# A change to a kernel

A Trainium2 kernel in raw Bass. Each change is traced through the code before it is run; then its result is given, and at the end why.

## The inputs

From the reference program:

~~~python
D_MODEL = 1024
BATCH = 1
SEQ = 256
DEPTH = 2
RET_HEADS = 8
RET_DK = 64
RET_DV = D_MODEL // RET_HEADS
RET_CHUNK = 128
RET_ROPE_BASE = 10000.0
ATT_HD = 64
ATT_HEADS = D_MODEL // ATT_HD
ATT_KV_HEADS = 4
WINDOW = 128
ATT_BLOCK = 128
ROPE_DIMS = ATT_HD // 4
ROPE_THETA = 500000.0
PEER_HEADS = 8
PEER_NKEYS = 128
PEER_EXPERTS = PEER_NKEYS * PEER_NKEYS
PEER_QDIM = 256
PEER_TOPK = 16
PEER_CHUNK = 128
EPS = 1e-6
NEG_INF = -1e30
kernel_name = "hybrid_retention_swa_peer_adaln"
_drawn_inputs = setup_inputs
def setup_inputs(seed: int = 0) -> dict:
    key = jax.random.key(seed)
    ks = jax.random.split(key, 18)
    D = D_MODEL
    in_w = 2 * RET_HEADS * RET_DK + 2 * RET_HEADS * RET_DV + ATT_HEADS * ATT_HD + 2 * ATT_KV_HEADS * ATT_HD + 2 * D
    nrm = jax.random.normal
    x = nrm(ks[0], (BATCH, SEQ, D), jnp.float32)
    c = nrm(ks[1], (BATCH, D), jnp.float32)
    positions = (jnp.arange(SEQ, dtype=jnp.int32)[None, :]
                 + jax.random.randint(ks[2], (BATCH, 1), 0, 1024, dtype=jnp.int32))
    ada_w = nrm(ks[3], (DEPTH, D, 6 * D), jnp.float32) * (0.2 * D ** -0.5)
    ada_b = nrm(ks[4], (DEPTH, 6 * D), jnp.float32) * 0.1
    norm1_g = 1.0 + 0.05 * nrm(ks[5], (DEPTH, D), jnp.float32)
    norm2_g = 1.0 + 0.05 * nrm(ks[6], (DEPTH, D), jnp.float32)
    w_in = nrm(ks[7], (DEPTH, D, in_w), jnp.float32) * D ** -0.5
    ret_gn_g = 1.0 + 0.05 * nrm(ks[8], (DEPTH, RET_HEADS * RET_DV), jnp.float32)
    sinks = 0.5 * nrm(ks[9], (DEPTH, ATT_HEADS), jnp.float32)
    w_out = nrm(ks[10], (DEPTH, D, D), jnp.float32) * D ** -0.5
    peer_wq = nrm(ks[11], (DEPTH, D, PEER_HEADS * PEER_QDIM), jnp.float32) * D ** -0.5
    peer_k1 = nrm(ks[12], (DEPTH, PEER_HEADS, PEER_NKEYS, PEER_QDIM // 2), jnp.float32) * (PEER_QDIM // 2) ** -0.5
    peer_k2 = nrm(ks[13], (DEPTH, PEER_HEADS, PEER_NKEYS, PEER_QDIM // 2), jnp.float32) * (PEER_QDIM // 2) ** -0.5
    peer_u = nrm(ks[14], (DEPTH, PEER_EXPERTS, D), jnp.float32) * D ** -0.5
    peer_v = nrm(ks[15], (DEPTH, PEER_EXPERTS, D), jnp.float32) * PEER_HEADS ** -0.5
    final_g = 1.0 + 0.05 * nrm(ks[16], (D,), jnp.float32)
    return {"x": x, "c": c, "positions": positions, "ada_w": ada_w, "ada_b": ada_b,
            "norm1_g": norm1_g, "norm2_g": norm2_g, "w_in": w_in, "ret_gn_g": ret_gn_g,
            "sinks": sinks, "w_out": w_out, "peer_wq": peer_wq, "peer_k1": peer_k1,
            "peer_k2": peer_k2, "peer_u": peer_u, "peer_v": peer_v, "final_g": final_g}
def setup_inputs(seed=0):
    import zlib
    import numpy as np
    out = dict(_drawn_inputs(seed))
    spreads = {}
    factors = {'norm1_g': 5.647, 'norm2_g': 5.557, 'ret_gn_g': 8.0, 'sinks': 32.762}
    for name, (base, spread) in spreads.items():
        noise = np.random.default_rng([zlib.crc32(name.encode()), seed]).standard_normal(out[name].shape)
        drawn = base * np.exp(spread * noise) if base else spread * noise
        out[name] = __import__('jax').numpy.asarray(drawn.astype(out[name].dtype))
    for name, factor in factors.items():
        out[name] = (out[name] * factor).astype(out[name].dtype)
    return out
~~~

## The kernel

This version passes the check below. Parts that the changes do not touch are left out, as marked.

~~~python
from contextlib import ExitStack
import concourse.bass as bass
import concourse.mybir as mybir
import numpy as np
F32 = mybir.dt.float32
F32R = mybir.dt.float32r
F16 = mybir.dt.float16
I32 = mybir.dt.int32
U32 = mybir.dt.uint32
U16 = mybir.dt.uint16
ALU = mybir.AluOpType
ACT = mybir.ActivationFunctionType
AX_X = mybir.AxisListType.X
ds = bass.ds
P = 128
D = 1024
SEQ = 256
DEPTH = 2
EPS = 1e-6
KC = D // P
TB = SEQ // P
RH, RDK, RDV = 8, 64, 128
AH, AKV, AHD = 16, 4, 64
# ... lines 24 to 26 left out
PH, NKEYS, TOPK = 8, 128, 16
UNITS = TB * PH
REMOVED = -3.0e38
C_RQ, C_RK, C_RV, C_AQ, C_AK, C_AV, C_GB, C_GA, C_RG = 0, 4, 8, 16, 24, 26, 28, 36, 44
V_HALF = 512
N_WIN = 52
N_ROT = 9
GA_RAW = 41
N_WOUT, N_WQ, N_U, N_V = KC, 2 * PH, NKEYS, NKEYS
B_WIN = 0
B_WOUT = B_WIN + N_WIN
B_WQ = B_WOUT + N_WOUT
B_U = B_WQ + N_WQ
B_V = B_U + N_U
N_TOKEN = C_AQ - C_RV + C_GB - C_AV
E_WIN = N_WIN - N_TOKEN
E_WQ, E_U, E_ALL = E_WIN, E_WIN + N_WQ, E_WIN + N_WQ + N_U
N_BLOCKS = B_V + N_V
RING = 4
LONG = 16
N_MOD = 6 * KC
# ... lines 48 to 57 stand in the diff
V_COPIES = 5
# ... lines 59 to 74 left out
W_PJ = 0
W_DS = W_PJ + N_WIN * SEQ
DW = SEQ + P
W_PT0 = W_DS
W_HF = W_DS + RH * DW
# ... lines 80 to 82 left out
W_DECAY = W_SQ + KC * SEQ
W_S0 = W_DECAY
W_PT1 = W_DECAY
W_TRIG = W_DECAY + RH * DW
W_MASK = W_TRIG + 4 * SEQ
W_VTOK = W_MASK + 2 * P
# ... lines 89 to 91 left out
W_QT = 0
W_KT = W_DECAY
# ... lines 94 to 101 stand in the diff
TOK_COPY_AT = N_U1 - 3
M_PROD = N_U1 + 6
N_PROD = N_U - M_PROD
# ... lines 105 to 111 stand in the diff
    return m - (C_AQ - C_RV) * (m >= C_AQ) - (C_GB - C_AV) * (m >= C_GB)
# ... lines 113 to 115 left out
def unit_at(i):
    pair, half, one = i // 4, i // 2 % 2, i % 2
# ... lines 118 to 130 left out
V_SINK = V_ADAB + DEPTH * N_MOD
V_C = V_SINK + DEPTH * AH
V_ALL = V_C + KC
# ... lines 134 to 138 left out
def ge(eng, sem, value):
    if isinstance(value, int) and value <= 0:
        return
    eng.wait_ge(sem, value)
class Steps:
    def __init__(self, eng, sem):
        self.eng, self.sem, self.n, self.shift = eng, sem, 0, 0
# ... lines 146 to 149 left out
    def wait(self, value=None):
# ... lines 151 to 161 left out
def build(nc, x, c, positions, consts, decay, mask, vectors, ada, win, wout, wq, keys, u, v, u_rows, out):
    ctx = ExitStack()
    with ctx:
        def sb(name, shape, dt=F32):
            return ctx.enter_context(nc.sbuf_tensor(name, shape, dt))
        def sem(name):
            return ctx.enter_context(nc.semaphore(name))
        big = sb("big", [P, NKEYS * SEQ])
        xT = sb("xT", [P, KC, SEQ])
        h_both = sb("h_both", [P, 2, KC, SEQ], F32R)
        h_hi, h_lo = h_both[:, 0], h_both[:, 1]
        raw = sb("raw", [P, RING, D])
        w_hi = sb("w_hi", [P, 2, D], F32R)
        w_lo = sb("w_lo", [P, 2, D], F32R)
        p_both = sb("p_both", [P, 2, 2, SEQ], F32R)
        p_hi, p_lo = p_both[:, :, 0], p_both[:, :, 1]
        cond = sb("cond", [P, D])
# ... lines 179 to 182 left out
        vec = sb("vec", [P, V_ALL])
# ... lines 184 to 193 left out
        cond_t = sb("cond_t", [P, KC])
# ... lines 195 to 205 left out
        def words(at, *shape):
            n = int(np.prod(shape))
            ap = big[:, at:at + n]
            if len(shape) == 1:
                return ap
            names = " ".join("abcd"[:len(shape)])
            return ap.rearrange(f"p ({names}) -> p {names}", **dict(zip("abcd", shape)))
        pj = words(W_PJ, N_WIN, SEQ)
# ... lines 214 to 226 left out
        qt = words(W_QT, 2 * PH, SEQ)
# ... lines 228 to 240 left out
        mod_ring2 = words(W_SCORE + D, 2, D)
        rows_in = [t[:].rearrange("p s b n -> p (s b n)")[:, D * a:D * (a + 1)] for t in (hot1, hot2) for a in range(2)]
        u_flat = u_rows
# ... lines 244 to 255 stand in the diff
        mod_in0 = [sem(f"mod_in0{s}") for s in range(MOD_FIRST)]
# ... lines 257 to 263 left out
        x_ready, sq_ready, ssq_ready, root_ready, scaled_x, hhi_ready, h_ready = map(sem, (
# ... lines 265 to 268 left out
        ret_scored, ret_decayed, ret_out, ret_copied = map(sem, ("ret_scored", "ret_decayed", "ret_out", "ret_copied"))
# ... lines 270 to 291 left out
        EV = E_ALL
        bank = lambda b: ps[:, b, :]
        E, M, Y = (0, 1), (2, 3), (4, 5, 6, 7)
# ... lines 295 to 297 left out
        def _(sp):
            def load(src, i, j, base, l):
                n = base + RING * i + j
                ge(sp, lo_ready, n - RING + 1)
                sp.dma_start(raw[:, j, :], src(l, RING * i + j)).then_inc(raw_in[j], 16)
# ... lines 303 to 309 left out
            def swap(l, g):
                c, half = (2 * g, RDK // 2) if g < 4 else (C_AQ + 2 * (g - 4), AHD // 8)
                ge(sp, rotated, N_ROT * l + g - 1)
                sp.wait_ge(out_taken, l * EV + evicted(c + 1) + 1)
                for at in (0, half, RDK, RDK + half):
                    to = at + half if at % RDK == 0 else at - half
                    sp.dma_start(rot_tmp[to:to + half, g % 2], pj[at:at + half, c:c + 2, :]).then_inc(swap_in[g % 2], 16)
            def mods_first(g, which):
                for a in range(2):
                    n = (SH1, SC1)[which] + 2 * g + a
                    s = MOD_GROUP * g + 2 * which + a
                    by_pe = which and g >= PE_GROUP
                    sp.dma_start(mod_first[:, s, :], ada[0, n]).then_inc(scale_in[g] if by_pe else mod_in0[s], 16)
            def win_first(j):
# ... lines 324 to 331 stand in the diff
            win_first(0)
# ... lines 333 to 340 stand in the diff
            mods_first(3, 1)
            win_first(5)
            mods_first(3, 0)
# ... lines 344 to 347 left out
            for l in range(DEPTH):
                base = l * N_BLOCKS
                for q, (count, src) in enumerate(srcs):
# ... lines 351 to 357 stand in the diff
                            for j in range(RING):
                                load(src, 0, j, base, l)
                            sp.wait_ge(block_done, l * N_BLOCKS)
                            sp.wait_ge(row_used, 2 * SP_STEPS * l)
                            for a in range(2):
                                mod_load(MOD_L[l] + a)
# ... lines 364 to 382 stand in the diff
                        for k in range(N_WOUT):
                            load(src, k // RING, k % RING, base, l)
                            mods_behind(B_WOUT + k)
# ... lines 386 to 428 left out
        def _(pool):
# ... lines 430 to 462 left out
        def _(act):
            st = Steps(act, act_step)
            def round_hi(n, j):
                act.wait_ge(raw_in[j], (n - j) * (16 // RING) + 16)
                ge(act, block_done, n - 1)
                nc.scalar.copy(w_hi[:, j % 2, :], raw[:, j, :]).then_inc(hi_ready, 1)
# ... lines 469 to 488 stand in the diff
            def root(q):
                act.wait_ge(ssq_ready, q + 1)
                nc.scalar.activation(rs[:, 0, :], bank(E[1])[:, 0:SEQ], ACT.Abs_reciprocal_sqrt, bias=eps,
                                     scale=1.0 / D).then_inc(root_ready, 1)
            def norm(q, sh, n):
                l = q // 2
# ... lines 495 to 500 stand in the diff
                        round_hi(k, k % RING)
                    act.wait_ge(scaled_x, KC * q + k + 1)
                    nc.scalar.activation(h_hi[:, k, :], hf[:, k, :], ACT.Identity, bias=mod[:, l, sh + k:sh + k + 1]
                                         ).then_inc(hhi_ready, 1)
                    if q == 0 and k % 2:
                        round_hi(k, k % RING)
                    if q == 0 and k == 1:
# ... lines 508 to 514 stand in the diff
                for a in range(KC // 2):
                    nc.scalar.copy(dst[:, 2 * a:2 * a + 2, :], bank(4 + a).rearrange("p (a t) -> p a t", a=2)).then_inc(out_taken, 2)
            for l in range(DEPTH):
                norm(2 * l, SH1, l * N_BLOCKS)
                def copy_v(f):
                    act.wait_ge(block_done, l * N_BLOCKS + C_RV + 4 * (f + 1))
                    for t in range(TB):
                        nc.scalar.copy(vtok[:, t, V_HALF * f:V_HALF * (f + 1)], bank((E, M)[f][t])).then_inc(v_copied, 1)
                def copy_av():
# ... lines 524 to 529 stand in the diff
                                                    ACT.Identity, accum_out=moment[:, 0, 4 * g + i:4 * g + i + 1])
                    last.then_inc(ret_copied, 1)
                def square(g):
                    act.wait_ge(gn_mean, 4 * l + g + 1)
                    for i in range(4 * g, 4 * g + 4):
                        nc.scalar.activation(junk, ro_tok[:, i, :], ACT.Square, bias=moment[:, 1, i:i + 1],
                                             accum_out=moment[:, 2, i:i + 1]).then_inc(gn_sq, 1)
                        act.wait_ge(gn_sq, TB * RH * l + i + 1)
                def normed(g):
                    if g == 0:
                        act.wait_ge(gn_shift, l + 1)
                    for i in range(4 * g, 4 * g + 4):
                        last = nc.scalar.activation(ro_tok[:, i, :], ro_tok[:, i, :], ACT.Identity,
                                                    bias=moment[:, 0, i:i + 1], scale=moment[:, 3, i:i + 1])
                    last.then_inc(gn_normed, 1)
                def scaled(g):
                    act.wait_ge(gn_turned, 4 * l + g + 1)
                    for a in range(2):
                        col = V_GN + KC * l + 2 * g + a
                        last = nc.scalar.activation(
                            ro[:, 2 * g + a, :].rearrange("p (t n) -> p t n", t=TB),
                            bank(6 + g % 2).rearrange("p (t a n) -> p a t n", t=TB, a=2)[:, a], ACT.Copy,
                            scale=vec[:, col:col + 1])
                    last.then_inc(gn_scaled, 1)
# ... lines 554 to 576 left out
                for m in range(N_WIN):
                    n = l * N_BLOCKS + m
# ... lines 579 to 587 stand in the diff
                        nc.scalar.copy(pj[:, m:m + 1, :], bank(E[m % 2])[:, SEQ:2 * SEQ]).then_inc(wide_copied, 1)
                    elif not (C_RV <= m < C_AQ or C_AV <= m < C_GB):
# ... lines 590 to 612 stand in the diff
                        copy_p(0, m - 35)
# ... lines 614 to 620 left out
                    if m in (41, 42):
                        gb = pj[:, C_GB + 4 * (m - 41):C_GB + 4 * (m - 40), :]
                        act.wait_ge(out_taken, l * EV + evicted(GA_RAW))
                        nc.scalar.activation(gb, gb, ACT.Sigmoid).then_inc(gates_in, 1)
# ... lines 625 to 639 left out
                def copy_scores(pair):
                    for g in (2 * pair, 2 * pair + 1):
                        act.wait_ge(score_ready, 8 * l + g + 1)
                        unit = PH * (g % 2) + 2 * pair
                        nc.scalar.copy(score[:, unit:unit + 2, :],
                                       bank(M[g % 2]).rearrange("p (a n) -> p a n", a=2)).then_inc(score_copied, 1)
# ... lines 646 to 657 stand in the diff
                                   ones[:, 0:DENSE // 2].unsqueeze(1).broadcast_to([P, 2 * (hi - lo), DENSE // 2])
# ... lines 659 to 680 left out
                for m in range(N_U):
# ... lines 682 to 707 left out
                    if m in (TOK_COPY_AT, TOK_COPY_AT + 1):
                        half = m - TOK_COPY_AT
# ... lines 710 to 737 left out
        def _(dve):
# ... lines 739 to 741 left out
            def low(n, j):
                dve.wait_ge(hi_ready, n + 1)
                tt(w_lo[:, j % 2, :], raw[:, j, :], w_hi[:, j % 2, :].bitcast(F32), ALU.subtract).then_inc(lo_ready, 1)
            mod_all = mod[:].rearrange("p l n -> p (l n)")
            def mod_block(n, row):
                s = n % 2
                nc.vector.tensor_tensor_reduce(row, row, cond[:], 1.0, 0.0, ALU.mult, ALU.add,
                                               mod_sum[:, s:s + 1]).then_inc(mod_used, 1)
                if s:
# ... lines 751 to 757 stand in the diff
                        dve.wait_ge(pos_in, 16)
# ... lines 759 to 767 left out
                else:
                    ts(sinw, ang, PI_SAFE, -PI_SAFE, ALU.min, ALU.max).then_inc(angles, 1)
# ... lines 770 to 800 left out
            def first_mods(g):
                by_pe = g >= PE_GROUP
                mine = 2 if by_pe else MOD_GROUP
                at = MOD_GROUP * (g % 2)
# ... lines 805 to 820 left out
            def norm(q, gain, sc, sh, n):
# ... lines 822 to 826 left out
                for k in range(KC):
# ... lines 828 to 838 left out
                    if k == LOW_AT and q and q % 2 == 0:
# ... lines 840 to 848 stand in the diff
                    dve.wait_ge(trig_in, 16 * l)
                def rotate(g):
                    a = 0 if g < 4 else 2
                    c = 2 * g if g < 4 else C_AQ + 2 * (g - 4)
                    cosb = trig[:, a:a + 1, :].broadcast_to([P, 2, SEQ])
                    sinb = trig[:, a + 1:a + 2, :].broadcast_to([P, 2, SEQ])
                    x2 = pj[:, c:c + 2, :]
                    uses = (N_ROT + 1 - g % 2) // 2 * l + g // 2 + 1
                    if l == 0:
                        dve.wait_ge(trig_made, 1 if g < 4 else 2)
                    dve.wait_ge(swap_in[g % 2], 16 * SWAPS * uses)
                    st.done(tt(x2, x2, cosb, ALU.mult))
                    tt(rot_tmp[:, g % 2], rot_tmp[:, g % 2], sinb, ALU.mult).then_inc(sin_done, 1)
                    dve.wait_ge(sin_done, N_ROT * l + g + 1)
                    st.wait()
                    tt(x2, x2, rot_tmp[:, g % 2], ALU.add).then_inc(rotated, 1)
                def decayed(h):
                    if h == 0:
                        dve.wait_ge(tables_in, 32 * (l + 1))
                    dve.wait_ge(ret_scored, RH * l + h + 1)
                    tt(ds_t[:, h, :], bank(4 + h % 2)[:, 0:DW], decay_t[:, h, :], ALU.mult).then_inc(ret_decayed, 1)
                def centre(g):
                    dve.wait_ge(ret_copied, 4 * l + g + 1)
                    ts(moment[:, 1, 4 * g:4 * g + 4], moment[:, 0, 4 * g:4 * g + 4], -1.0 / RDV, None, ALU.mult
                       ).then_inc(gn_mean, 1)
# ... lines 874 to 910 left out
                def merge(g):
# ... lines 912 to 914 left out
                    dve.wait_ge(out_taken, l * EV + evicted(C_RG + 2 * g + 1) + 1)
# ... lines 916 to 921 left out
                def merged_lo(g):
                    h2 = slice(2 * g, 2 * g + 2)
                    hi2, lo2 = (h_hi[:, h2, :], h_lo[:, h2, :]) if g else (p_hi[:], p_lo[:])
# ... lines 925 to 932 stand in the diff
                    at = [j for j in range(N_WIN) if wide(l, j)].index(m)
                    dve.wait_ge(wide_copied, at + 1)
                    tt(pj[:, m, :], pj[:, m, :], bank(E[m % 2])[:, 0:SEQ], ALU.add).then_inc(out_taken, 1)
                for m in range(N_WIN):
                    n = l * N_BLOCKS + m
                    if m and wide(l, m - 1):
# ... lines 939 to 955 stand in the diff
                            masked((m - 29) // 4, 2 * ((m - 29) % 4) + j)
# ... lines 957 to 1007 left out
                def unit(at, j):
# ... lines 1009 to 1033 left out
                    if j == 4:
# ... lines 1035 to 1040 left out
                        us.done(tt(pick, pick, idx.unsqueeze(2).broadcast_to([P, 2, TOPK, TOPK]), ALU.mult))
                        us.wait()
# ... lines 1043 to 1055 stand in the diff
                def hot(b):
# ... lines 1057 to 1197 left out
                for k in range(KC):
                    if k < KC - 1:
                        dve.wait_ge(y_done, (KC - 1) * l + k + 1)
                    else:
                        dve.wait_ge(block_done, (l + 1) * N_BLOCKS)
# ... lines 1203 to 1210 left out
        def _(pe):
            mm, turn = nc.tensor.matmul, nc.tensor.transpose
# ... lines 1213 to 1220 stand in the diff
                    if both:
                        mm(bank(E[s]).rearrange("p (a t) -> p a t", a=2), w, h_both[:, :, k, :], start=(k == 0), stop=False,
# ... lines 1223 to 1226 left out
                pe.wait_ge(lo_ready, n + 1)
# ... lines 1228 to 1230 left out
                last.then_inc(block_done, 1)
            def first_scales(g):
                if g == PE_GROUP:
                    pe.wait_ge(cond_t_ready, 1)
                pe.wait_ge(scale_in[g], 16 * 2)
                for a in range(2):
                    for k in range(KC):
# ... lines 1238 to 1263 stand in the diff
            def project_wide(l, m, j, after_wide=True):
                s, n = j % 2, l * N_BLOCKS + B_U + m
                pe.wait_ge(hi_ready, n + 1)
                pe.wait_ge(out_taken, l * EV + E_U + m - 2)
# ... lines 1268 to 1271 left out
                pe.wait_ge(lo_ready, n + 1)
# ... lines 1273 to 1293 left out
            pe.wait_ge(small_in, 16)
# ... lines 1295 to 1301 stand in the diff
                    o = [bank(b) for b in (E, M)[f]]
                    def part(t, c, w, h):
                        return mm(o[t], h[:, 2 * q + c, P * t:P * (t + 1)], w[:, s, V_HALF * c:V_HALF * (c + 1)],
                                  start=(q == 0 and c == 0 and w is w_hi and h is h_hi),
# ... lines 1306 to 1311 stand in the diff
                    pe.wait_ge(lo_ready, n + 1)
# ... lines 1313 to 1315 left out
                    last.then_inc(block_done, 1)
# ... lines 1317 to 1336 left out
                def ret_score(i):
                    pe.wait_ge(rotated, N_ROT * l + (3 if i < 2 else 4))
                    if i:
                        pe.wait_ge(ret_decayed, RH * l + 2 * i)
                    q_, k_ = pj[:, C_RQ + i, :], pj[:, C_RK + i, :]
                    half = [slice(RDK * a, RDK * (a + 1)) for a in range(2)]
                    for a in range(2):
                        mm(bank(4 + a)[:, 0:SEQ], k_[half[a], 0:P], q_[half[a], :], start=True, stop=True)
                    for a in range(2):
                        mm(bank(4 + a)[:, SEQ:DW], k_[half[a], P:SEQ], q_[half[a], P:SEQ], start=True, stop=True
                           ).then_inc(ret_scored, 1)
                def ret_sum(g):
                    pe.wait_ge(v_copied, V_COPIES * l + (2 if g < 2 else 4))
                    pe.wait_ge(ret_decayed, RH * l + 2 * g + 2)
                    if g >= 2:
                        pe.wait_ge(ret_copied, 4 * l + g - 1)
                    for h in (2 * g, 2 * g + 1):
                        o = [bank(6 + g % 2)[:, SEQ * t + RDV * (h % 2):SEQ * t + RDV * (h % 2 + 1)] for t in range(TB)]
                        v_ = [vtok[:, t, RDV * h:RDV * (h + 1)] for t in range(TB)]
                        mm(o[0], ds_t[:, h, 0:P], v_[0], start=True, stop=True)
                        mm(o[1], ds_t[:, h, P:SEQ], v_[0], start=True, stop=False)
                        last = mm(o[1], ds_t[:, h, SEQ:DW], v_[1], start=False, stop=True)
                    last.then_inc(ret_out, 1)
                def turn_ret(g):
                    pe.wait_ge(gn_normed, 4 * l + g + 1)
                    if g < 2:
                        pe.wait_ge(ret_copied, 4 * l + g + 3)
                    else:
                        pe.wait_ge(gn_scaled, 4 * l + g - 1)
                    for i in range(4):
                        last = turn(bank(6 + g % 2)[:, P * i:P * (i + 1)], ro_tok[:, 4 * g + i, :], ident)
                    last.then_inc(gn_turned, 1)
# ... lines 1369 to 1397 left out
                def att_sum(b):
# ... lines 1399 to 1403 left out
                    for h in range(AH):
                        kv = h // (AH // AKV)
                        o = ps[AHD * (h % 2):AHD * (h % 2 + 1), (4 if b else 6) + h // 8, P * (h // 2 % 4):P * (h // 2 % 4 + 1)]
                        for kb in range(b + 1):
# ... lines 1408 to 1414 stand in the diff
                        project_av(m)
                    else:
# ... lines 1417 to 1428 stand in the diff
                        turn_p(0, m - 35)
# ... lines 1430 to 1435 left out
                for k in range(N_WOUT):
# ... lines 1437 to 1439 left out
                    pe.wait_ge(hi_ready, n + 1)
# ... lines 1441 to 1455 left out
                    else:
# ... lines 1457 to 1459 left out
                        pe.wait_ge(lo_ready, n + 1)
                        for m in range(KC):
                            last = part(m, 2)
# ... lines 1463 to 1469 stand in the diff
                    pe.wait_ge(out_taken, l * EV + E_WQ + 4 * pair + 4)
                    for g in (2 * pair, 2 * pair + 1):
                        if g >= 2:
                            pe.wait_ge(score_copied, 8 * l + g - 1)
                        for a in range(4):
                            h, side, t = 2 * pair + a // 2, a % 2, g % 2
# ... lines 1476 to 1485 stand in the diff
                def turn_tokens():
# ... lines 1487 to 1613 left out
def kernel(x, c, positions, ada_w, ada_b, norm1_g, norm2_g, w_in, ret_gn_g, sinks, w_out,
# ... lines 1615 to 1617 left out
    arr = {k: np.asarray(a) for k, a in dict(
# ... lines 1619 to 1621 left out
    def blocks(w):
        l, d, n = w.shape
        return w.reshape(l, d // P, P, n // P, P).transpose(0, 3, 2, 1, 4).reshape(l, n // P, P, d)
# ... lines 1625 to 1628 left out
    at, start = {}, 0
    for name, w in widths.items():
        at[name] = np.arange(start, start + w)
        start += w
    heads = [h for a in (0, 8) for j in range(4) for h in (a + j, a + 4 + j)]
# ... lines 1634 to 1642 stand in the diff
    keys = np.stack([arr["peer_k1"], arr["peer_k2"]], axis=2)
    u5 = arr["peer_u"].reshape(DEPTH, NKEYS, NKEYS, KC, P)
    vec = np.concatenate([
# ... lines 1646 to 1650 left out
    ins = {
        "x": arr["x"].reshape(SEQ, KC, P).transpose(2, 1, 0),
        "c": arr["c"].reshape(D),
        "positions": arr["positions"].reshape(SEQ),
        "consts": con, "decay": decay, "mask": mask, "vectors": vec,
# ... lines 1656 to 1662 stand in the diff
        "u_rows": arr["peer_u"].reshape(DEPTH, NKEYS, NKEYS, D).transpose(0, 2, 1, 3).reshape(-1, D),
# ... lines 1664 to 1675 left out
~~~

## The check

Each version is built for the chip and then run in the instruction-level simulator with its race detector on. The run must end, and the outputs must be finite and agree with the reference within bounds. A version can fail by a data race, a semaphore race, a deadlock, NaN or inf, wrong values, a read of memory that it has not written, or a refusal by the build. The simulator fills memory that was never written with NaN and refuses most reads of bytes that still belong to an earlier tile.

## Change 1, to the kernel above

~~~diff
--- before.py
+++ after.py
@@ -48,10 +48,15 @@
 SH1, SC1, G1, SH2, SC2, G2 = range(0, N_MOD, KC)
 MOD_FIRST = 2 * KC
 MOD_GROUP = 4
-MOD_AT = (14, 15, 16, 18, 21, 23, 25, 27, 37, 39, 41, 42, 43, 44, 45, 47, 49, 51, 52, 53, 54, 55, 56, 57,
-          B_WQ + 2, B_WQ + 3, B_WQ + 4, B_WQ + 5, B_WQ + 6, B_WQ + 7)
+MOD_WQ = tuple(B_WQ + m for m in range(1, 7))
+MOD_AT = ((16, 18, 19, 21, 23, 25, 27, 37, 38, 39, 40, 41, 42, 43, 44, 45, 47, 49, 51, 52, 53, 54, 55, 56) + MOD_WQ,
+          (5, 7, 9, 11, 12, 13, 14, 16, 18, 19, 21, 23, 25, 27, 42, 43, 47, 49, 51, 52, 53, 54, 55, 56) + MOD_WQ)
+ROTATE_AT = ((9, 10, 11, 12), (4, 6, 8, 10))
+SWAP_BEHIND = ((12, 12, 14, 15), (5, 7, 9, 11))
+RET_AT = (14, 10)
+ANGLE_AT = 13
 PE_GROUP = 2
-MOD_WIN = len(MOD_AT)
+MOD_WIN = len(MOD_AT[0])
 MOD_V_AT = (tuple(range(78, 78 + 3 * 16, 3)) + (N_U + 4, N_U + 10), (N_U + 4, N_U + 10))
 MOD_L = (MOD_FIRST, MOD_FIRST + MOD_WIN + len(MOD_V_AT[0]))
 assert MOD_L[1] + MOD_WIN + len(MOD_V_AT[1]) == DEPTH * N_MOD
@@ -94,8 +99,8 @@
 W_SCORE = 28672
 assert NKEYS * DENSE <= W_SCORE
 UNIT_BLOCKS = 5
-UNITS_AT = {9: 1, 10: 1, 11: 2, 12: 1, 13: 2, 14: 1, 15: 1}
-N_EARLY = sum(UNITS_AT.values())
+Q_FIRST = 7
+N_EARLY = N_WQ - Q_FIRST
 N_U1 = UNIT_BLOCKS * UNITS - N_EARLY
 TURN_AT = N_U1 + 2
 G_FIRST = N_U1 + 5
@@ -105,7 +110,7 @@
 WIDE_U = range(TOK_AT - 1, N_U1)
 EU = (1, 6, 7, 0)
 def wide(l, m):
-    return l > 0 and (C_AQ <= m < C_AV or C_GB <= m < GA_RAW)
+    return l > 0 and (2 <= m < C_RV or C_AQ <= m < C_AV or C_GB <= m < GA_RAW)
 def evicted(m):
     if m >= B_WQ:
         return E_WQ + m - B_WQ
@@ -244,12 +249,13 @@
         v_flat = v.rearrange("l m p d -> (l m p) d")
         rot_tmp = words(W_ROT, 2, 2, SEQ)
         rs = words(W_VTOK, 3, SEQ)
-        tw = words(W_VTOK + 4 * SEQ, 6, SEQ)
+        tw = [words(at, 4, SEQ) for at in (W_VTOK + 4 * SEQ, W_HF)]
         sig = words(W_S1, D)
         turned_at = words(W_S1 + D, 2, SEQ)
         raw_in = [sem(f"raw_in{s}") for s in range(RING)]
         hi_ready, lo_ready, block_done, out_taken = map(sem, ("hi_ready", "lo_ready", "block_done", "out_taken"))
-        small_in, vec_in, x_in, c_in, pos_in = map(sem, ("small_in", "vec_in", "x_in", "c_in", "pos_in"))
+        small_in, vec_in, c_in, pos_in = map(sem, ("small_in", "vec_in", "c_in", "pos_in"))
+        x_in = [sem(f"x_in{a}") for a in range(2)]
         act_step, vec_step, unit_step = map(sem, ("act_step", "vec_step", "unit_step"))
         sig_c, cond_ready, angles, trig_made, trig_out, trig_in = map(sem, (
             "sig_c", "cond_ready", "angles", "trig_made", "trig_out", "trig_in"))
@@ -324,8 +330,10 @@
                 load(lambda l, m: win[l, m], j // RING, j % RING, 0, 0)
             sp.dma_start(con[:], consts).then_inc(small_in, 16)
             sp.dma_start(turned_at[:, 0, :].bitcast(I32), positions.partition_broadcast(P)).then_inc(pos_in, 16)
+            for a in range(2):
+                half = slice(a * KC // 2, (a + 1) * KC // 2)
+                sp.dma_start(xT[:, half, :], x[:, half, :]).then_inc(x_in[a], 16)
             sp.dma_start(cond[:], c.partition_broadcast(P)).then_inc(c_in, 16)
-            sp.dma_start(xT[:], x).then_inc(x_in, 16)
             sp.dma_start(vec[:], vectors).then_inc(vec_in, 16)
             for which in range(2):
                 mods_first(0, which)
@@ -333,8 +341,8 @@
             win_first(1)
             for which in range(2):
                 mods_first(1, which)
+            mods_first(2, 1)
             win_first(2)
-            mods_first(2, 1)
             win_first(3)
             mods_first(2, 0)
             win_first(4)
@@ -351,7 +359,7 @@
                     first = 0
                     def mods_behind(n):
                         for k in range(2, MOD_WIN):
-                            if n == MOD_AT[k - 2] + 5:
+                            if n == MOD_AT[l][k - 2] + 5:
                                 mod_load(MOD_L[l] + k)
                     if q == 0:
                         if l:
@@ -364,19 +372,19 @@
                             sp.wait_ge(trig_out, 16)
                             sp.dma_start(words(W_TRIG, 4 * SEQ), trig_dram).then_inc(trig_in, 16)
                         for m in range(RING if l else KC, N_WIN):
-                            load(src, m // RING, m % RING, base, l)
-                            mods_behind(m)
-                            if m == KC + 1:
+                            if m == (RING if l else KC + 2):
                                 sp.dma_start(words(W_DECAY, RH * DW), decay).then_inc(tables_in, 16)
                                 sp.dma_start(mask_t, mask).then_inc(tables_in, 16)
                                 if l == 0:
                                     for a in range(2):
                                         mod_load(MOD_FIRST + a)
-                            if l == 0 and m == 13:
+                            load(src, m // RING, m % RING, base, l)
+                            mods_behind(m)
+                            if l == 0 and m == ANGLE_AT + 7:
                                 sp.wait_ge(trig_made, 2)
                                 sp.dma_start(trig_dram, words(W_TRIG, 4 * SEQ)).then_inc(trig_out, 16)
                             for g in range(N_ROT):
-                                if m == ((12, 12, 14, 15)[g] if g < 4 else C_AQ + 2 * (g - 4) + 5):
+                                if m == (SWAP_BEHIND[l][g] if g < 4 else C_AQ + 2 * (g - 4) + 5):
                                     swap(l, g)
                         first = N_WIN // RING
                     if q == 1:
@@ -469,20 +477,19 @@
             def take(n, dst, func, j):
                 act.wait_ge(block_done, n + 1)
                 nc.scalar.activation(dst, bank(E[j % 2])[:, 0:SEQ], func).then_inc(out_taken, 1)
-            act.wait_ge(c_in, 16)
-            nc.scalar.activation(sig, cond[:], ACT.Sigmoid).then_inc(sig_c, 1)
-            act.wait_ge(vec_in, 16)
-            nc.scalar.activation(cond_t[:], vec[:, V_C:V_C + KC], ACT.Sigmoid).then_inc(sig_c, 1)
+            def sigmoids():
+                act.wait_ge(c_in, 16)
+                nc.scalar.activation(sig, cond[:], ACT.Sigmoid).then_inc(sig_c, 1)
+                act.wait_ge(vec_in, 16)
+                nc.scalar.activation(cond_t[:], vec[:, V_C:V_C + KC], ACT.Sigmoid).then_inc(sig_c, 1)
             act.wait_ge(small_in, 16)
             def root_table():
                 nc.scalar.activation(small[:, 0, 3, 0:1], eps, ACT.Abs_reciprocal_sqrt)
             def squares(q):
-                if q == 0:
-                    root_table()
                 for k in range(KC):
                     if q == 0:
-                        if k == 0:
-                            act.wait_ge(x_in, 16)
+                        if k % 4 == 0:
+                            act.wait_ge(x_in[k // 4], 16)
                     else:
                         act.wait_ge(x_ready, KC * (q - 1) + k + 1)
                     nc.scalar.activation(sq[:, k, :], xT[:, k, :], ACT.Square).then_inc(sq_ready, 1)
@@ -495,6 +502,9 @@
                 squares(q)
                 if q:
                     round_hi(n + 1, (n + 1) % RING)
+                else:
+                    sigmoids()
+                    root_table()
                 root(q)
                 for k in range(KC):
                     if q == 0 and k % 2 == 0:
@@ -508,7 +518,7 @@
                         turn_angles(0)
             def turn_angles(a):
                 act.wait_ge(angles, 2 * a + 2)
-                nc.scalar.activation(words(W_TRIG + 2 * a * SEQ, 2 * SEQ), tw[:, 2 * a:2 * a + 2, :].rearrange("p a t -> p (a t)"),
+                nc.scalar.activation(words(W_TRIG + 2 * a * SEQ, 2 * SEQ), tw[a][:, 0:2, :].rearrange("p a t -> p (a t)"),
                                      ACT.Sin).then_inc(trig_made, 1)
             def take_eight(n, dst):
                 act.wait_ge(block_done, n + KC)
@@ -524,6 +534,8 @@
                     act.wait_ge(block_done, l * N_BLOCKS + C_GB)
                     nc.scalar.copy(vtok[:, :, D:VW], bank(M[1]).rearrange("p (t n) -> p t n", t=TB)).then_inc(v_copied, 1)
                 def copy_ret(g):
+                    if l == 0 and g == 0:
+                        act.wait_ge(trig_made, 2)
                     act.wait_ge(ret_out, 4 * l + g + 1)
                     for i in range(4):
                         last = nc.scalar.activation(ro_tok[:, 4 * g + i, :], bank(6 + g % 2)[:, P * i:P * (i + 1)],
@@ -579,9 +591,9 @@
                     if l or m >= KC - 2:
                         round_hi(n + 2, (m + 2) % RING)
                     func = ACT.Copy if m < GA_RAW else ACT.Sigmoid if m < C_RG else ACT.Silu
-                    if m == KC - 1:
-                        take_eight(l * N_BLOCKS, pj[:, 0:KC, :])
-                    if m < KC:
+                    if l == 0 and m == KC - 1:
+                        take_eight(0, pj[:, 0:KC, :])
+                    if l == 0 and m < KC:
                         continue
                     if wide(l, m):
                         act.wait_ge(block_done, n + 1)
@@ -590,23 +602,24 @@
                         if wide(l, m - 1):
                             act.wait_ge(out_taken, l * EV + evicted(m))
                         take(n, pj[:, m:m + 1, :], func, m)
-                    if l == 0 and m == KC:
+                    if l == 0 and m == ANGLE_AT + 3:
                         turn_angles(1)
                     if m in (11, 15):
                         copy_v((m - 11) // 4)
                     if m == C_GB - 1:
                         copy_av()
-                    if m in (16, 18, 20, 22):
-                        copy_ret((m - 16) // 2)
-                    if m in (19, 21, 23, 25):
-                        square((m - 19) // 2)
-                    if m == 25:
+                    at = m - RET_AT[l]
+                    if at in (4, 6, 8, 10):
+                        copy_ret((at - 4) // 2)
+                    if at in (7, 9, 11, 13):
+                        square((at - 7) // 2)
+                    if at == 13:
                         nc.scalar.activation(moment[:, 3, :], moment[:, 2, :], ACT.Sqrt, bias=eps,
                                              scale=1.0 / RDV).then_inc(gn_std, 1)
-                    if 27 <= m < 31:
-                        normed(m - 27)
-                    if 31 <= m < 35:
-                        scaled(m - 31)
+                    if 15 <= at < 19:
+                        normed(at - 15)
+                    if 19 <= at < 23:
+                        scaled(at - 19)
                     if 33 <= m < 37:
                         exps(0, m - 33)
                     if 35 <= m < 39:
@@ -646,12 +659,9 @@
                 for m in range(N_WQ):
                     n = l * N_BLOCKS + B_WQ + m
                     round_hi(n + 2, (m + 2) % RING)
-                    if m == KC - 1:
-                        take_eight(l * N_BLOCKS + B_WQ, qt[:, 0:KC, :])
-                    if m >= KC:
-                        take(n, qt[:, m:m + 1, :], ACT.Copy, m)
-                    if m in (8, 12, 14):
-                        copy_scores((8, 12, 14).index(m))
+                    take(n, qt[:, m:m + 1, :], ACT.Copy, m)
+                    if m in (6, 10, 14):
+                        copy_scores((m - 6) // 4)
                 def fill(g):
                     lo, hi = M_PROD + 4 * g, min(M_PROD + 4 * g + 4, N_U)
                     nc.scalar.copy(acts[:, lo:hi, :].rearrange("p m (h t) -> p (m h) t", h=2),
@@ -751,7 +761,7 @@
                     dve.wait_ge(mod_used, n + 1)
                     st.link(tt(mod_all[:, n - 1:n + 1], mod_sum[:, 0:2], vec[:, V_ADAB + n - 1:V_ADAB + n + 1], ALU.add))
             def angle(a, half):
-                cosw, sinw, ang, turns = tw[:, 2 * a, :], tw[:, 2 * a + 1, :], tw[:, 4, :], tw[:, 5, :]
+                cosw, sinw, ang, turns = (tw[a][:, i, :] for i in range(4))
                 if half == 0:
                     if a == 0:
                         dve.wait_ge(small_in, 16)
@@ -840,9 +850,6 @@
                         low(n + 1, (n + 1) % RING)
                 if q:
                     h_low(q, sh, KC - 1)
-                else:
-                    for half in range(2):
-                        angle(1, half)
             for l in range(DEPTH):
                 norm(2 * l, V_N1 + KC * l, SC1, SH1, l * N_BLOCKS)
                 if l:
@@ -925,8 +932,8 @@
                     dve.wait_ge(mhi_ready, 4 * l + g + 1)
                     tt(lo2, hf[:, h2, :], hi2.bitcast(F32), ALU.subtract).then_inc(mlo_ready, 1)
                 def mod_at(m):
-                    if m in MOD_AT:
-                        k = MOD_AT.index(m)
+                    if m in MOD_AT[l]:
+                        k = MOD_AT[l].index(m)
                         dve.wait_ge(mod_in1[k % 2], 16 * (MOD_WIN // 2 * l + k // 2 + 1))
                         mod_block(MOD_L[l] + k, mod_ring1[:, k % 2, :])
                 def add_wide(m):
@@ -939,17 +946,20 @@
                         add_wide(m - 1)
                     if m >= (1 if l else KC - 1):
                         low(n + 1, (m + 1) % RING)
-                    if 9 <= m < 13:
-                        rotate(m - 9)
-                    if m in (13, 15, 17, 19):
-                        decayed(m - 13)
-                        decayed(m - 12)
+                    if l == 0 and m in (ANGLE_AT, ANGLE_AT + 1):
+                        angle(1, m - ANGLE_AT)
+                    if m in ROTATE_AT[l]:
+                        rotate(ROTATE_AT[l].index(m))
+                    at = m - RET_AT[l]
+                    if at in (1, 3, 5, 7):
+                        decayed(at - 1)
+                        decayed(at)
                     mod_at(m)
-                    if m in (18, 20, 22, 24):
-                        centre((m - 18) // 2)
+                    if at in (6, 8, 10, 12):
+                        centre((at - 6) // 2)
                     if m in (20, 22, 24, 26, 28):
                         rotate(4 + (m - 20) // 2)
-                    if m == 27:
+                    if at == 15:
                         norm_terms()
                     if 29 <= m < 37:
                         for j in (0, 1):
@@ -1043,13 +1053,11 @@
                         us.done(nc.vector.tensor_reduce(res[:, 0:2, i, :], pick, AX_X, ALU.add))
                 nd = DENSE
                 nc.vector.tensor_copy(ident_r, ident).then_inc(ident_ready, 1)
-                early = 0
                 for m in range(1, N_WQ):
                     low(l * N_BLOCKS + B_WQ + m + 1, (B_WQ + m + 1) % RING)
                     mod_at(B_WQ + m)
-                    for _ in range(UNITS_AT.get(m, 0)):
-                        unit(early // UNIT_BLOCKS, early % UNIT_BLOCKS)
-                        early += 1
+                    if m >= Q_FIRST:
+                        unit((m - Q_FIRST) // UNIT_BLOCKS, (m - Q_FIRST) % UNIT_BLOCKS)
                 n0 = l * N_BLOCKS + B_U
                 gt = res[:, 2, :, :]
                 shift_w = s0.rearrange("p (a b) -> p a b", a=UNITS)
@@ -1213,8 +1221,7 @@
             def project(n, e, j, both=False, nd=SEQ, behind=2):
                 s = j % 2
                 pe.wait_ge(hi_ready, n + 1)
-                if e is not None:
-                    ge(pe, out_taken, e - behind + 1)
+                ge(pe, out_taken, e - behind + 1)
                 o = bank(E[s])[:, 0:nd]
                 for k in range(KC):
                     w = w_hi[:, s, P * k:P * (k + 1)]
@@ -1238,26 +1245,52 @@
                         last = mm(bank(2 + g - PE_GROUP)[:, a:a + 1], mod_first[:, MOD_GROUP * g + 2 + a, P * k:P * (k + 1)],
                                   cond_t[:, k:k + 1], start=(k == 0), stop=(k == KC - 1))
                 last.then_inc(scale_made, 1)
-            def project_eight(q, n):
+            def project_eight():
                 for k in range(KC):
                     s = k % 2
                     def part(m, w, h):
                         return mm(bank(4 + m // 2)[:, SEQ * (m % 2):SEQ * (m % 2 + 1)], w[:, s, P * m:P * (m + 1)], h[:, k, :],
                                   start=(k == 0 and m % 2 == 0 and w is w_hi and h is h_hi),
                                   stop=(k == KC - 1 and w is w_lo), skip_group_check=True)
-                    pe.wait_ge(hi_ready, n + k + 1)
-                    pe.wait_ge(hhi_ready, KC * q + k + 1)
+                    pe.wait_ge(hi_ready, k + 1)
+                    pe.wait_ge(hhi_ready, k + 1)
                     for m in range(KC):
                         part(m, w_hi, h_hi)
-                    pe.wait_ge(h_ready, KC * q + k + 1)
+                    pe.wait_ge(h_ready, k + 1)
                     for m in range(KC):
                         part(m, w_hi, h_lo)
-                    pe.wait_ge(lo_ready, n + k + 1)
+                    pe.wait_ge(lo_ready, k + 1)
                     for m in range(KC):
                         last = part(m, w_lo, h_hi)
                     last.then_inc(block_done, 1)
-                    if q == 0 and k in (2, 4):
-                        first_scales(PE_GROUP + (k - 2) // 2)
+                    if k in (1, 4):
+                        first_scales(PE_GROUP + k // 4)
+            def project_pair(q, n, e):
+                o = [bank(E[s])[:, 0:SEQ] for s in range(2)]
+                def with_hi(s, k):
+                    mm(o[s], w_hi[:, s, P * k:P * (k + 1)], h_hi[:, k, :], start=(k == 0), stop=False)
+                def with_lo(s, k):
+                    return mm(o[s], w_hi[:, s, P * k:P * (k + 1)], h_lo[:, k, :], start=False, stop=(k == KC - 1))
+                def low_with_hi(s, k):
+                    mm(o[s], w_lo[:, s, P * k:P * (k + 1)], h_hi[:, k, :], start=False, stop=False)
+                pe.wait_ge(hi_ready, n + 2)
+                ge(pe, out_taken, e)
+                pe.wait_ge(lo_ready, n + 1)
+                for k in range(KC):
+                    pe.wait_ge(hhi_ready, KC * q + k + 1)
+                    for s in range(2):
+                        with_hi(s, k)
+                    low_with_hi(0, k)
+                    if k:
+                        pe.wait_ge(h_ready, KC * q + k)
+                        for s in range(2):
+                            with_lo(s, k - 1)
+                pe.wait_ge(h_ready, KC * (q + 1))
+                with_lo(0, KC - 1).then_inc(block_done, 1)
+                pe.wait_ge(lo_ready, n + 2)
+                for k in range(KC):
+                    low_with_hi(1, k)
+                with_lo(1, KC - 1).then_inc(block_done, 1)
             def add_half(j):
                 return mm(bank(EU[j % 4])[:, 0:DENSE], ident_r, p_both[:, 1, j % 2, 0:DENSE], start=False, stop=True,
                           skip_group_check=True)
@@ -1295,7 +1328,10 @@
             for k in range(KC):
                 square_sum(0, k)
             for l in range(DEPTH):
-                project_eight(2 * l, l * N_BLOCKS)
+                if l:
+                    project_pair(2 * l, l * N_BLOCKS, l * EV)
+                else:
+                    project_eight()
                 def project_v(m):
                     n = l * N_BLOCKS + m
                     s, f, q = m % 2, (m - C_RV) // 4, (m - C_RV) % 4
@@ -1306,6 +1342,8 @@
                                   stop=(q == 3 and c == 1 and w is w_lo))
                     pe.wait_ge(hi_ready, n + 1)
                     for t in range(TB):
+                        if l and f == 0 and q == 0:
+                            pe.wait_ge(out_taken, l * EV + C_RV - 1 + t)
                         for c in range(2):
                             part(t, c, w_hi, h_hi)
                             part(t, c, w_hi, h_lo)
@@ -1408,7 +1446,7 @@
                             last = mm(o, vtok[:, kb, D + AHD * kv:D + AHD * (kv + 1)], p_t[b][:, h, kb, :],
                                       start=(kb == 0), stop=(kb == b))
                     last.then_inc(att_out, 1)
-                for m in range(KC, N_WIN):
+                for m in range(2 if l else KC, N_WIN):
                     if C_RV <= m < C_AQ:
                         project_v(m)
                     elif C_AV <= m < C_GB:
@@ -1417,12 +1455,13 @@
                         if m in (C_AQ, C_AQ + 1):
                             pe.wait_ge(v_copied, V_COPIES * l + m - C_AQ + 1)
                         project(l * N_BLOCKS + m, l * EV + evicted(m), m % RING, wide(l, m))
-                    if m in (12, 14, 16, 18):
-                        ret_score((m - 12) // 2)
-                    if m in (16, 18, 20, 22):
-                        ret_sum((m - 16) // 2)
-                    if 30 <= m < 34:
-                        turn_ret(m - 30)
+                    at = m - RET_AT[l]
+                    if at in (0, 2, 4, 6):
+                        ret_score(at // 2)
+                    if at in (4, 6, 8, 10):
+                        ret_sum((at - 4) // 2)
+                    if 18 <= at < 22:
+                        turn_ret(at - 18)
                     if 29 <= m < 37:
                         att_score((m - 29) // 4, (m - 29) % 4)
                     if 35 <= m < 39:
@@ -1463,7 +1502,7 @@
                     last.then_inc(block_done, 1)
                 pe.wait_ge(out_taken, l * EV + E_WIN)
                 square_sums(2 * l + 1)
-                project_eight(2 * l + 1, l * N_BLOCKS + B_WQ)
+                project_pair(2 * l + 1, l * N_BLOCKS + B_WQ, l * EV + E_WQ)
                 def scores(pair):
                     if pair == 0:
                         pe.wait_ge(keys_in, 16 * (l + 1))
@@ -1476,10 +1515,10 @@
                             last = mm(bank(M[g % 2])[:, P * a:P * (a + 1)], qt[:, 2 * h + side, P * t:P * (t + 1)],
                                       kt[:, 2 * h + side, :], start=True, stop=True)
                         last.then_inc(score_ready, 1)
-                for m in range(KC, N_WQ):
-                    project(l * N_BLOCKS + B_WQ + m, l * EV + E_WQ + m if m >= KC + 2 else None, m % RING)
-                    if m in (8, 11, 13):
-                        scores((8, 11, 13).index(m))
+                for m in range(2, N_WQ):
+                    project(l * N_BLOCKS + B_WQ + m, l * EV + E_WQ + m, m % RING)
+                    if m in (5, 9, 13):
+                        scores((m - 5) // 4)
                 for m in range(2):
                     project(l * N_BLOCKS + B_U + m, l * EV + E_U + m, m % RING, nd=DENSE)
                 scores(3)
@@ -1634,9 +1673,7 @@
     at["aq"] = at["aq"].reshape(AH, AHD)[heads].reshape(-1)
     order = np.concatenate([at[n] for n in ("rq", "rk", "rv", "aq", "ak", "av", "gb", "ga", "rg")])
     win = blocks(arr["w_in"][:, :, order])
-    win[:, :KC] = arr["w_in"][:, :, order[:D]].reshape(DEPTH, KC, P, D)
-    wq = blocks(arr["peer_wq"])
-    wq[:, :KC] = arr["peer_wq"][:, :, :D].reshape(DEPTH, KC, P, D)
+    win[0, :KC] = arr["w_in"][0][:, order[:D]].reshape(KC, P, D)
     rv, av = (arr["w_in"][:, :, at[n]] for n in ("rv", "av"))
     win[:, C_RV:C_AQ] = rv.reshape(DEPTH, 4, 2, P, 2, V_HALF).transpose(0, 4, 1, 3, 2, 5).reshape(DEPTH, C_AQ - C_RV, P, D)
     win[:, C_AV:C_GB] = av.reshape(DEPTH, 2, 4, P, SEQ).transpose(0, 1, 3, 2, 4).reshape(DEPTH, C_GB - C_AV, P, D)
@@ -1656,7 +1693,7 @@
         "ada": ada,
         "win": win,
         "wout": arr["w_out"].reshape(DEPTH, KC, P, D),
-        "wq": wq,
+        "wq": blocks(arr["peer_wq"]),
         "keys": keys.transpose(0, 4, 1, 2, 3).reshape(DEPTH, P, 2 * PH * NKEYS),
         "u": u5.transpose(0, 2, 4, 3, 1).reshape(DEPTH, NKEYS, P, D),
         "v": arr["peer_v"].reshape(DEPTH, NKEYS, NKEYS, D).transpose(0, 2, 1, 3),
~~~

### Trace

1. The diff, hunk by hunk.
- `MOD_AT`, `ROTATE_AT`, `SWAP_BEHIND`, `RET_AT` become per layer; `ANGLE_AT = 13`; `Q_FIRST = 7`; `wide` adds blocks 2..7 for l = 1.
- `tw` becomes two regions: `W_VTOK + 4 * SEQ` and `W_HF`; `x_in` splits into two semaphores.
- SP: table and first mod loads move to `m == (RING if l else KC + 2)`; the trig store to m = 20; swaps follow `SWAP_BEHIND`.
- ACT: sigmoids follow `squares`; `copy_ret` waits on `trig_made`; `take_eight` only for l = 0; `turn_angles(1)` at m = 16; scores copied at 6, 10, 14.
- DVE: `angle(1, ·)` at m = 13, 14; retention steps at `m - RET_AT[l]`; one unit step per m from 7.
- PE: `project_pair` on banks 0, 1; `project_v` waits on `out_taken`; `first_scales` at k = 1, 4; scores at 5, 9, 13.
- Host: `win[1]` and `wq` use `blocks`.

2. Counts. Both `MOD_AT` rows hold 24 + 6 = 30 entries, as before, so `MOD_L` is unchanged. `N_EARLY` = 16 − 7 = 9; the old sum 1+1+2+1+2+1+1 is 9. `E_WIN` = 52 − 10 = 42, `E_WQ` = 42. No new tensor, one more semaphore.

3. Retention offsets. With `RET_AT[0] = 14`: `ret_score` at 14, 16, 18, 20; `decayed` at 15..21; `ret_sum` and `copy_ret` at 18..24; `centre` 20..26; `square` 21..27; `normed` 29..32; `turn_ret` 32..35; `scaled` 33..36. All move by +2 together; l = 1 moves by −2. The printed waits among them (`ret_scored`, `ret_decayed`, `ret_copied`, `gn_*`) are counts by g, so they are independent of position. The attention steps sharing banks 4 and 5 at m = 29..36 have their waits left out.

4. `tw[1]` at `W_HF`. It covers 1024 words. `copy_ret(0)` now waits `trig_made >= 2`, an increment from `turn_angles(1)` earlier on ACT (m = 16 against 18), so a write of `ro_tok` follows the Sin read. Writes into `tw[1]` come on DVE at m = 13; DVE has then passed `low(14)`, which waits `hi_ready >= 15`, issued on ACT after `norm` read `hf`. That closes the ACT side; the definitions of `hf` and `ro_tok` are left out.

5. Does moving `angle(1)` stall? `rotate(4)` at DVE m = 20 needs `trig_made >= 2`: DVE angles at 13, 14, ACT at 16. `round_hi(18)` precedes it and needs `block_done >= 17`, that is PE block 16, needing `low(16)` at DVE m = 15, after `decayed(0), decayed(1)`, needing `ret_score(0)` at PE 14, needing `rotated >= 3` from DVE m = 11. Every link points backward. SP waits `trig_made` after load 20, already reachable.

6. Mod ring, l = 0. Loads 0, 1 go before load 10; load k goes behind block `MOD_AT[0][k-2] + 5`: k = 2 behind 21, used at DVE m = 19. Load 21 needs `lo_ready >= 18`, from `low(17)` at DVE m = 16. Load 2 reuses the slot freed at DVE m = 16. DVE m = 19 first runs `low(20)`, loaded earlier. No cycle: the consumer of load k sits at least 3 blocks after that of k−2 (16→19, 37→39?). 37→39 is 2: load behind 42 needs `lo_ready >= 39`, `low(38)` at DVE m = 37, before `mod_at(39)`. So the "3 blocks" rule is wrong and a gap of 2 suffices. For `MOD_WQ` = 61..66: use at 63 needs load behind 66, `lo_ready >= 63`, `low(62)` at WQ m = 1. Fine. Use at 61 follows 55+5 = 60; whether the WQ loop calls `mods_behind` is left out; old entries 56, 57 needed 61, 62.

7. Mod ring, l = 1. First loads: the printed `for a in range(2): mod_load(MOD_L[l] + a)` precede m = 4; uses at 5, 7. Use at 9 follows load 10 (`lo_ready` base+7, `low(6)` at DVE m = 5). No stall there.

8. Swaps, l = 1. `swap(1,0)` behind load 5 waits `out_taken >= EV + 2`: takes of blocks 0, 1. `project_pair` needs `hi_ready n+2`, `lo_ready n+2`, made in `norm`. ACT m = 0 runs `round_hi(n+2)` after `block_done >= n+1`, then takes 0. ACT m = 1: `round_hi(3)`, take 1. Reachable. `swap(1,1)` behind load 7 waits `EV + 4`: `add_wide(3)` at DVE m = 4, before `rotate(0)`. Load 7 needs `low(3)`. `swap(1,2)` behind 9 waits `EV + 6` (`add_wide(5)`, DVE m = 6) and `rotated >= 9+1`; used at DVE m = 8. Load 9 needs `low(5)`. `swap(1,3)` behind 11: load 11 needs `low(7)` at m = 6, `EV + 8` from `add_wide(7)` at DVE m = 8; used at 10. No cycle.

9. `out_taken` now has two incrementers at the start of layer 1: ACT for blocks 0, 1 and DVE from block 2. Can DVE's first increment overtake ACT's? `add_wide(2)` waits `wide_copied >= 1`, made by ACT at m = 2, issued after takes 0 and 1. The Trainium skill page "PSUM — Partial Sum Buffer" states the ScalarE queue is strict FIFO. The same ACT→DVE handover occurs at m = 16 after no take. The DVE increment is transitively after both takes through `wide_copied`, which closes it. Reverse handover: after block 7 come token blocks, then wide 16.. on DVE again.

10. Banks 0, 1 in layer 1. `project(2)` waits `out_taken >= EV + 1`, take 0 done; block 3 waits `EV + 2`. `project_v(8)` writes bank E[t] after `EV + 7 + t`: add of block 6 (bank 0) and block 7 (bank 1). Correct. `project_pair` opens each bank with `start=(k == 0)` on `with_hi`, and ends with `stop` at k = 7; 24 matmuls per bank, two groups in separate banks.

11. Entry of `project_pair`. For WQ, `ge(out_taken, l*EV + 42)` matches the wait before `square_sums`. But `root` reads `bank(E[1])` on ACT, while `with_hi(1, 0)` writes bank 1. It waits `hhi_ready >= KC*q + 1`, which ACT issues after `scaled_x`, itself downstream of `root_ready`. Ordered. `lo_ready n+2` comes from `low(n+1)` in DVE `norm`, which the printed condition `q and q % 2 == 0` gives for q = 2; for odd q the source is left out. `w_lo` slot 1 is read only after that wait.

12. WQ takes and scores. `scores(0)` at PE 5 waits `E_WQ + 4`, takes 0..3; scores(1) at 9 waits +8; (2) at 13 waits +12. `copy_scores(0)` at ACT 6 precedes DVE unit 0 at m = 7; nine steps reach unit index 1 only. `take` writes `qt` at `W_QT = 0`, over `pj`, after `block_done`, downstream of the merge. The removed `take_eight` took its `block_done` wait with it; `take` has its own. Banks M at PE m = 5 are not shared with `project`.

13. Start. `first_scales(2)` at k = 1 needs `cond_t_ready` and `scale_in[2]`; `mods_first(2, 1)` now precedes `win_first(2)`, sigmoids precede `root`. DVE's first read of `xT` follows `root_ready`, behind squares that waited on both halves. Sigmoid sits after `squares`, which write other buffers.

14. Tables for l = 1 load before load 4, after `block_done >= N_BLOCKS` and the trig reload; the region's users in layer 0, `kt` and `s0` among them, are finished by then.

15. No printed line shows a fault. The riskiest new accesses are `tw[1]` over `W_HF`, closed by `act.wait_ge(trig_made, 2)`, and banks 0, 1 in `project_v`, closed by the new `out_taken` wait. Unseen waits on banks 4..7 leave a race possible. The forecast is a pass.

Verdict before the run: it passes the check (chance of passing: 57 in 100).

### Result

The version passed the check. It also gave the right result on a Trainium2 chip.

## Why change 1 passed

A near version failed with a data race:

~~~text
RaceCondition: Single-core race (core 0)
WRITE(big) without proper synchronization with prior op READ(big) which is Activation instruction #50, but this WRITE is only synchronized with Activation instructions through #49.
Prior Instruction I-2366 : ACT Activation wait:S[angles]>=4 out=[dt.float32@big_set+24064:[[32768, 128], [1, 512]]] in=[dt.float32@big_set+16384:[[32768, 128], [1, 512]], 0, 1, 0] func=ActivationFunctionType.Sin  update:S[trig_made]++1
[cut]
~~~

From that version to this one:

~~~diff
--- before.py
+++ after.py
@@ -535,4 +535,6 @@
                     nc.scalar.copy(vtok[:, :, D:VW], bank(M[1]).rearrange("p (t n) -> p t n", t=TB)).then_inc(v_copied, 1)
                 def copy_ret(g):
+                    if l == 0 and g == 0:
+                        act.wait_ge(trig_made, 2)
                     act.wait_ge(ret_out, 4 * l + g + 1)
                     for i in range(4):
~~~

The riskiest edit puts `tw[1]` at `W_HF` and moves `turn_angles(1)` to m = 16, two trips before `copy_ret(0)` at m = 18.

The message's prior instruction, I-2366, is that Sin. It waits `angles >= 4` (a = 1) and reads 512 words at 16384, which is `W_HF` = 52·256 + 8·384. The write is cut from the message. It is likely the first activation of `copy_ret(0)` into `ro_tok`, whose placement is not printed; that function is the only one the near diff touches.

Without the added lines `copy_ret(0)` waits only on `ret_out`, and the message finds the write synchronized with Activation instructions through #49, one short of the Sin, #50. `act.wait_ge(trig_made, 2)` is met only by the Sin's own increment, the second on `trig_made`, so the write follows the completed read. The earlier kernel had no such wait: all of `tw` lay at `W_VTOK + 4 * SEQ`, and its second Sin ran at m = 8.

The rule comes from the message: overwriting bytes needs a semaphore path from their last reader or, on one engine, an explicit drain behind it, unless both are packets of one DMA ring. If the writer is `copy_ret`, queue order on ScalarE did not count. The Trainium skill page "PSUM — Partial Sum Buffer" calls that queue strict FIFO. The near version on a chip: not run.

The trace in hindsight. Step 4 decided it: it tied `tw[1]` over `W_HF` to `act.wait_ge(trig_made, 2)`, though `ro_tok` and `hf` are not printed.

Step 5 is false in "`low(16)` at DVE m = 15, after `decayed(0), decayed(1)`": in that trip `low(n + 1, ...)` is issued before both. The absence of a stall stands.

Step 9 rested on ScalarE queue order; the pass shows the checker raised nothing there. Its "The same ACT→DVE handover occurs at m = 16" is false for layer 1: the last `out_taken` increment before block 16 comes from `add_wide(7)`, which is already on DVE. The absence of a fault stands. Steps 3, 6, 11, 13 and 14 rested on left-out lines: banks 4..7, `mods_behind` for the WQ blocks, the chain from `root_ready`, the source of `lo_ready` for odd q, the earlier users of `W_DECAY`. The pass settles these for the checker.

To carry over. When a change moves a scratch view onto words of a shared SBUF tensor that another view also uses, find the scratch's last reader and the next writer of those words, and, for a compute reader, check that a semaphore incremented by that reader (or by a later compute instruction of its engine, or behind an explicit drain or a draining barrier there) is waited on before the write, directly or through other waits, or that on one engine an explicit drain stands between them, also when both may sit on one compute engine's queue.
